# A change to a kernel

A Trainium2 kernel in raw Bass. Each change is traced through the code before it is run; then its result is given, and at the end why.

## The inputs

From the reference program:

~~~python
D_MODEL = 1024
BATCH = 1
SEQ = 512
DEPTH = 1
D_MIX = D_MODEL
D_POOL = D_MIX // 2
POOL_WINDOWS = (2, 4, 8, 16)
N_POOL_GROUPS = len(POOL_WINDOWS)
POOL_GROUP = D_POOL // N_POOL_GROUPS
D_SSM = D_MIX - D_POOL
SSM_GROUP = 16
N_SSM_GROUPS = D_SSM // SSM_GROUP
SSM_STATE = 64
N_DIR = 2
DT_MIN = 0.001
DT_MAX = 0.1
N_EXPERT_GROUPS = 4
EXPERTS_PER_GROUP = 8
TOP_K_IN_GROUP = 2
D_EXPERT = D_MODEL // 4
D_PLE = 256
RMS_EPS = 1e-6
kernel_name = 'hymba_pool_s5_hmoe_block'
F32 = jnp.float32
~~~

The reference program's inputs, by name, type and shape:

~~~text
x: float32 [1, 512, 1024]
p: float32 [1, 1, 512, 256]
g_mix: float32 [1, 1024]
w_in: float32 [1, 1024, 1024]
pool_w: float32 [1, 4, 128, 128]
pool_scale: float32 [1, 512]
ssm_a_re: float32 [1, 2, 32, 64]
ssm_a_im: float32 [1, 2, 32, 64]
ssm_log_dt: float32 [1, 2, 32]
ssm_b_re: float32 [1, 2, 32, 64, 16]
ssm_b_im: float32 [1, 2, 32, 64, 16]
ssm_c_re: float32 [1, 2, 32, 16, 64]
ssm_c_im: float32 [1, 2, 32, 16, 64]
ssm_d: float32 [1, 512]
glu_w: float32 [1, 512, 512]
glu_b: float32 [1, 512]
w_out: float32 [1, 1024, 1024]
g_ffn: float32 [1, 1024]
router_grp_w: float32 [1, 1024, 4]
router_grp_b: float32 [1, 4]
router_exp_w: float32 [1, 4, 1024, 8]
router_exp_b: float32 [1, 4, 8]
exp_w_gate: float32 [1, 4, 8, 1024, 256]
exp_w_up: float32 [1, 4, 8, 1024, 256]
exp_w_down: float32 [1, 4, 8, 256, 1024]
g_ple: float32 [1, 1024]
ple_gate_w: float32 [1, 1024, 1024]
ple_gate_b: float32 [1, 1024]
ple_proj_w: float32 [1, 256, 1024]
g_final: float32 [1024]
~~~

## The kernel

This version passes the check below. Parts that the changes do not touch are left out, as marked.

~~~python
from contextlib import ExitStack
import concourse.bass as bass
import numpy as np
from concourse import mybir
ALU = mybir.AluOpType
ACT = mybir.ActivationFunctionType
AX = mybir.AxisListType
F32 = mybir.dt.float32
I32 = mybir.dt.int32
P = 128
T = 512
DM = 1024
NT = T // P
# ... lines 14 to 22 left out
NCH = T // L
GB = 8
NB = G // GB
NG = 4
NEG = 8
NE = NG * NEG
# ... lines 29 to 31 left out
CAP = 64
HALF = CAP // 2
FIRST, HIGH, LOW = 8, 16, 8
NU = FIRST + HIGH + LOW // 2
# ... lines 36 to 42 stand in the diff
LOADS = 8
YBUF = 3
XBUF = 2
# ... lines 46 to 52 left out
def constants():
# ... lines 54 to 64 left out
    lower = np.broadcast_to(np.arange(NEG, 0, -1).astype(np.float32), (P, NEG))
    pair = (2 * (np.arange(NT)[None, :, None] * P + np.arange(P)[:, None, None])
# ... lines 67 to 73 stand in the diff
C_ID, C_TRI, C_ONE, C_EDGE, C_LOW, C_PAIR, C_HALF, C_TIE, C_NUM, C_PART, C_END = (
    0, 128, 256, 384, 448, 456, 464, 465, 466, 594, 618)
def at(t, parts, off, dims):
    p0, p1 = parts
    width = t.shape[1]
    return bass.AP(t, p0 * width + off, [[width, p1 - p0]] + [list(d) for d in dims])
# ... lines 80 to 85 left out
class Chain:
    def __init__(self, eng, sem):
        self.eng, self.sem, self.n = eng, sem, 0
    def do(self, ins):
        ins.then_inc(self.sem, 1)
        self.n += 1
        return self.n
    def settle(self):
        self.eng.wait_ge(self.sem, self.n)
def build(nc, A, out):
    ctx = ExitStack()
    with ctx:
# ... lines 98 to 105 left out
        ring = sb("ring", 12 * PIECE)
# ... lines 107 to 111 left out
        cst = sb("cst", C_END)
        rw = sb("rw", KC * (NG + NE))
# ... lines 114 to 116 left out
        logit = sb("logit", NT * (NG + NE))
# ... lines 118 to 131 left out
        bank = [ctx.enter_context(nc.psum_tensor(f"bank{k}", [P, 512], F32)) for k in range(8)]
# ... lines 133 to 162 left out
        M_XT, M_SG, M_HT, M_Y, M_XG = 0, 2048, 2304, 2560, 4096
# ... lines 164 to 170 stand in the diff
        for name, n in (("pr", NT * 32), ("pa", 2 * NT * 32), ("px", NT * 32), ("gm", NT), ("d4", NT * 4), ("e4", NT * 4), ("gs", NT), ("gp", NT),
# ... lines 172 to 199 left out
        ss_done, rms_root, rstd_done, turned_ps, ut_done = (
            sem(n) for n in ("ss_done", "rms_root", "rstd_done", "turned_ps", "ut_done"))
# ... lines 202 to 226 left out
        xg_ready = [sem(f"xg_ready{k}") for k in range(XBUF)]
        ys_stored = [sem(f"ys_stored{k}") for k in range(YBUF)]
        xT_ps, xT_sb, gu_ps, sg_sb, hg_sb, hT_ps, hT_sb, dn_ps, dn_sb = (
            sem(n) for n in ("xT_ps", "xT_sb", "gu_ps", "sg_sb", "hg_sb", "hT_ps", "hT_sb", "dn_ps", "dn_sb"))
# ... lines 231 to 236 left out
        ld_pairs = [sem(f"ld_pairs{t}") for t in range(NT)]
        comb, gate_ps, gate_in, gate_sb, gated, fin_done = (
            sem(n) for n in ("comb", "gate_ps", "gate_in", "gate_sb", "gated", "fin_done"))
        stored, half_root = sem("stored"), sem("half_root")
        again_dve, again_pe, again_act, again_in = scan_b, k_ps, zw_done, tbl_set
        AGAIN_DVE, AGAIN_PE, AGAIN_ACT, AGAIN_IN = NCH - 2, 6, 4, 16 * 2 * NT
        DVE_TILE, PE_TILE, ACT_TILE = 11, 4, 4
# ... lines 244 to 249 left out
        Y_BANK, A_BANK, P_BANK = (0, 1, 2, 4), (5, 6, 7), (2, 4, 2, 4)
# ... lines 251 to 259 left out
            return at(zbuf, ALL, Z_POOL + half * PW_ + PAD + col, [[1, n]])
# ... lines 261 to 278 stand in the diff
                AFTER.append(q)
        def place(u, k):
            found = []
            for n in range(members(u)):
                i = SPOT[ORDER.index((u, k, n))]
                found.append((ring, i * PIECE) if i < 12 else (big, (i - 12) * PIECE) if i < 16 else
                             (zbuf, (i - 16) * PIECE) if i < 18 else (h, (i - 18) * PIECE) if i < 20 else (ut, (i - 20) * PIECE))
# ... lines 286 to 292 stand in the diff
        O_SLOT, O_Y = 6 * PIECE, (NU - 3) % YBUF
# ... lines 294 to 304 left out
        def combined_rows(t, n):
            return 6 * t + 4 + n + 1 if t < EARLY else 6 * EARLY + 4 * (NT - EARLY) + 2 * (t - EARLY) + n + 1
# ... lines 307 to 327 left out
        def weights(eng, p, sorted_at):
            u, k, n = ORDER[p]
            to, w = place(u, k)[n], (wg_d, wu_d, wd_d)[k]
            if u < 2 and k < 2:
# ... lines 332 to 338 stand in the diff
            at_rank = {}
            def sorted_at(r):
                if not at_rank:
                    sp.wait_ge(sort_sb, LISTED)
                if r not in at_rank:
                    at_rank[r] = sp.value_load(at(order_i, (0, 1), r, [[1, 1]]), min_val=0, max_val=NE - 1)
                return at_rank[r]
            for t in range(NT):
                sp.dma_start(at(h, ALL, t * DM, [[1, DM]]), x_d[t * P:(t + 1) * P, :]).then_inc(ld_x[t], 16)
                if t == 1:
                    sp.dma_start(cst[:, :], A["consts"]).then_inc(ld_c, 16)
# ... lines 350 to 436 left out
            weights(sp, 18, sorted_at)
            sp.wait_ge(v_stored[1], 32)
            sp.wait_ge(xT_ps, 2)
            weights(sp, 19, sorted_at)
            def load_gate(half, done):
                sp.dma_start(at(ring, ALL, E_WPLE[half], [[512, KC], [1, 512]]),
                             dr(A["ple_gate_w"], half * 512, [[DM, P], [P * DM, KC], [1, 512]])).then_inc(done, 16)
# ... lines 444 to 451 stand in the diff
                if p == PPW_LOAD:
                    sp.wait_ge(gu_ps, 5)
                    sp.wait_ge(dn_ps, 3)
                    sp.dma_start(at(ring, ALL, E_PPW, [[DM, 2], [1, DM]]),
                                 dr(A["ple_proj_w"], 0, [[DM, P], [P * DM, 2], [1, DM]])).then_inc(ld_ppw, 16)
                sp.wait_ge(gu_ps if k < 2 else dn_ps, e + 1)
                weights(sp, p, sorted_at)
            sp.wait_ge(sort_sb, AUX)
            with sp.If(most(sp) > CAP):
                sp.wait_ge(dn_ps, NU)
# ... lines 462 to 469 left out
                sp.wait_ge(dn_ps, NU + NE * ROUNDS)
# ... lines 471 to 474 left out
        def _(act):
# ... lines 476 to 497 left out
            def x_root(t):
                act.wait_ge(ss_done, t + 1)
                act.activation(at(small, ALL, S_RS + t, [[1, 1]]), at(small, ALL, S_SS + t, [[1, 1]]), ACT.Sqrt,
                               bias=at(small, ALL, S_EPS, [[1, 1]]), scale=1.0 / DM).then_inc(rms_root, 1)
# ... lines 502 to 701 left out
            def silu(e):
                act.wait_ge(gu_ps, e + 1)
# ... lines 704 to 706 left out
            def y_out(e):
                act.wait_ge(dn_ps, e + 1)
# ... lines 709 to 717 left out
            def root(ss, rs, t, count):
                mean_root(at(h, ALL, t * DM, [[1, DM]]), sg_at(2 * t, DM), ss, t, ss_done)
                act.wait_ge(ss_done, NT + count)
                act.activation(at(small, ALL, rs + t, [[1, 1]]), at(small, ALL, ss + t, [[1, 1]]), ACT.Sqrt,
                               bias=at(small, ALL, S_EPS, [[1, 1]]), scale=1.0 / DM).then_inc(rms_root, 1)
            def sigmoid(n):
                act.wait_ge(gate_in, n + 1)
                act.activation(sg_at(n), sg_at(n), ACT.Sigmoid).then_inc(gate_sb, 1)
            def norm3(t):
                act.wait_ge(comb, combined_rows(t, 1))
                root(S_SS3, S_RS3, t, ROOT3[t])
            silu(0)
            for e in range(NU):
# ... lines 731 to 746 left out
                if e == 20:
                    norm3(0)
# ... lines 749 to 757 stand in the diff
            with act.If(most(act) > CAP):
                act.wait_ge(dn_sb, NU)
                with act.Fori(0, ROUNDS) as r:
                    with act.Fori(0, NE) as e:
                        turn = act.snap(r * NE + e + 1)
                        count = act.snap(turn + NU)
                        act.wait_ge(gu_ps, count)
                        act.activation(at(moe, (0, CAP), M_SG, [[1, DE]]), at(bank[1], (0, CAP), 0, [[1, DE]]),
                                       ACT.Silu).then_inc(sg_sb, 1)
                        act.wait_ge(dn_ps, count)
                        copy(at(moe, ALL, M_Y + O_Y * 512, [[1, 512]]), bank[4][:, :], dn_sb)
                for t in range(REDONE):
                    done = AGAIN_DVE + t * DVE_TILE
                    act.wait_ge(again_dve, done + 6)
                    mean_root(at(h, ALL, t * DM, [[1, DM]]), sg_at(2 * t, DM), S_SS3, t, again_act)
                    act.wait_ge(again_act, AGAIN_ACT + t * ACT_TILE + 1)
                    act.activation(at(small, ALL, S_RS3 + t, [[1, 1]]), at(small, ALL, S_SS3 + t, [[1, 1]]), ACT.Sqrt,
                                   bias=at(small, ALL, S_EPS, [[1, 1]]), scale=1.0 / DM).then_inc(again_act, 1)
# ... lines 776 to 781 stand in the diff
            def norm4(t):
                act.wait_ge(gated, 2 * (t + 1))
                root(S_SS4, S_RS4, t, ROOT4[t])
            def square_half(n, col):
                act.wait_ge(gated, n + 1)
                act.activation(sg_at(n), at(h, ALL, n * 512, [[1, 512]]), ACT.Square,
                               accum_out=at(small, ALL, col, [[1, 1]])).then_inc(ss_done, 1)
            norm3(2)
            norm4(0)
            norm4(1)
            norm3(NT - 1)
            sigmoid(4)
# ... lines 794 to 803 left out
            act.activation(at(small, ALL, S_RS4 + NT - 1, [[1, 1]]), at(small, ALL, S_SS4 + NT - 1, [[1, 1]]), ACT.Sqrt,
                           bias=at(small, ALL, S_HALF, [[1, 1]]), scale=1.0 / DM).then_inc(rms_root, 1)
        @block.vector
        def _(dve):
            own = Chain(dve, dve_step)
            def tt(o, a, b, op):
                return dve.tensor_tensor(o, a, b, op)
            def seq(ins):
                own.do(ins)
                own.settle()
            def inverse(col, n, count):
                dve.wait_ge(rms_root, count)
# ... lines 816 to 823 left out
            dve.memset(at(logit, ALL, 0, [[1, P]]), 0.0).then_inc(eps_set, 1)
# ... lines 825 to 1008 left out
            def pick(o, a, b, c, op0, op1):
                return dve.scalar_tensor_tensor(o, a, b, c, op0, op1)
# ... lines 1011 to 1062 left out
            def first_pair(t0, n):
# ... lines 1064 to 1066 left out
                for e in range(2):
                    got = pick(qv("X1", [[P, n], [1, CAP]], t0 * P + e * CAP), cv(C_NUM, [[0, n], [1, CAP]]), 1.0,
# ... lines 1069 to 1119 left out
            tt(last("d4", [[1, 4]], 4), l4, last("gm", [[0, 4]], 1), ALU.subtract).then_inc(d4_done, 1)
            one, four, eight = [[1, NT]], [[4, NT], [1, 4]], [[NEG, NT], [1, NEG]]
            tt(qv("df", one), qv("m2", one), qv("m1", one), ALU.subtract).then_inc(d4_done, 1)
# ... lines 1123 to 1139 left out
            x_out(0, xT_sb, 2, V_FB)
            for e in range(2):
                tt(qv("oh", [[P, 2 * NT], [1, CAP]], e * CAP), cv(C_NUM, [[0, 2 * NT], [1, CAP]]),
                   qv("r1", [[1, 2 * NT], [0, CAP]]), ALU.is_equal).then_inc(place_done, 1)
# ... lines 1144 to 1156 stand in the diff
                dve.tensor_scalar(o, table, 1, None, ALU.logical_shift_right).then_inc(done, 1)
# ... lines 1158 to 1160 left out
            seq(dve.tensor_scalar(at(tblw, ALL, 0, [[1, FIRST]]), bank[6][:, 0:FIRST], float(EMPTY), None, ALU.add))
            def indices(first, n):
                for k, parts in enumerate(((0, CAP), (CAP, P))):
# ... lines 1164 to 1170 left out
            def order():
# ... lines 1172 to 1176 left out
                dve.tensor_copy(at(logit, (0, NE), 0, [[1, P]]), at(bank[7], (0, NE), P, [[1, P]])).then_inc(sort_sb, 1)
# ... lines 1178 to 1182 left out
            def classes():
# ... lines 1184 to 1186 left out
                tt(at(rw, ALL, RW_E, [[NT + 1, EARLY], [1, NT]]), at(rw, ALL, RW_LAST, [[0, EARLY], [1, NT]]),
                   cv(C_NUM, [[1, EARLY], [0, NT]]), ALU.is_le).then_inc(sort_sb, 1)
            def positions():
# ... lines 1190 to 1198 left out
                own.do(dve.tensor_copy(at(rw, ALL, RW_G + NT, [[NT, EARLY], [1, NT]]),
                                       at(rw, ALL, RW_E, [[NT + 1, EARLY], [1, NT]])))
                dve.wait_ge(sort_ps, PLACED)
                own.do(dve.tensor_copy(at(rw, ALL, RW_X + NT, [[NT, EARLY], [1, NT]]),
                                       at(bank[7], ALL, PS_POS, [[NT + 1, EARLY], [1, NT]])))
                own.do(dve.tensor_copy(col(RW_N + 1, EARLY), at(bank[7], ALL, PS_POS + NT, [[NT + 1, EARLY]])))
                own.settle()
                seq(tt(col(RW_W, NT + rows), col(RW_X + NT, NT + rows), col(RW_X, NT + rows), ALU.subtract))
# ... lines 1207 to 1221 stand in the diff
                                ).then_inc(sort_sb, 1)
                for c, src in enumerate((S_ROOT2, S_V, S_V + NT)):
                    dve.tensor_copy(at(rw, ALL, RW_SRC + c, [[4, NT]]), at(small, ALL, src, [[1, NT]])).then_inc(sort_sb, 1)
                dve.tensor_scalar(at(rw, ALL, RW_SRC + 3, [[4, NT]]), tokens2, 0.5, None, ALU.mult).then_inc(sort_sb, 1)
            def inverted():
                dve.wait_ge(aux_moved, AUX_BACK)
                dve.tensor_copy(inv_i[:, :], at(rw, ALL, RW_PA + 3, [[4, NT]])).then_inc(sort_sb, 1)
# ... lines 1229 to 1238 left out
            def hidden(src, signal):
                for j in range(2):
                    tt(at(vrow, (j * CAP, j * CAP + CAP), 0, [[1, P]]), at(moe, (0, CAP), M_SG + j, [[2, P]]),
                       at(src, (CAP, P), j, [[2, P]]), ALU.mult).then_inc(signal, 1)
# ... lines 1243 to 1249 left out
            def step(e, between=None):
                if e != 1:
                    step_hidden(e)
                if between is not None:
                    gate(between)
                dve.wait_ge(hT_ps, e + 1)
                least(dve, dn_ps, e - 1)
                dve.tensor_copy(at(moe, ALL, M_HT + (e % 2) * P, [[1, P]]), bank[3][:, 0:P]).then_inc(hT_sb, 1)
                if e == 0:
                    order()
                    weights_and_slots()
                if e == 1:
                    x_step(1)
                elif e > 0 and e % 2 == 0 and e + 2 < NU:
                    x_step(e // 2 + 1)
                if e == P_ROWS + 1:
                    spread()
# ... lines 1267 to 1292 left out
            def pair_added(t, n, k):
                home, off = pairs_at(t)
                hv = at(h, ALL, t * DM + n * 512, [[1, 512]])
                return dve.scalar_tensor_tensor(hv, at(home, ALL, off + k * DM + n * 512, [[1, 512]]), scale_at(t, 1 + k), hv,
                                                ALU.mult, ALU.add)
            def scaled_sum(t, n):
                hv = at(h, ALL, t * DM + n * 512, [[1, 512]])
                return dve.tensor_scalar(hv, hv, scale_at(t, 0), None, ALU.mult)
            def pairs_added(t):
                dve.wait_ge(ld_pairs[t], 32)
                for n in range(2):
                    pair_added(t, n, 0).then_inc(comb, 1)
                    dve.wait_ge(comb, paired(t, n) + 1)
                    pair_added(t, n, 1).then_inc(comb, 1)
            def early_sum(t):
                pairs_added(t)
                for n in range(2):
                    dve.wait_ge(comb, paired(t, n) + 2)
                    scaled_sum(t, n).then_inc(comb, 1)
            def late_sum(t):
                for n in range(2):
                    hv = at(h, ALL, t * DM + n * 512, [[1, 512]])
                    dve.wait_ge(cmb_ps, 2 * (t - EARLY) + n + 1)
                    dve.wait_ge(comb, paired(t, n) + 2)
                    dve.scalar_tensor_tensor(hv, hv, scale_at(t, 0), bank[T_BANK[t][n]][:, :], ALU.mult, ALU.add
                                             ).then_inc(comb, 1)
# ... lines 1319 to 1321 left out
            def turned_g_ple(t):
                for n in range(2):
                    dve.wait_ge(turned_ps, KC + 1 + NT + 2 * t + n + 1)
                    gained(t, n).then_inc(ut_done, 1)
            def root3(t):
                inverse(S_RS3 + t, 1, NT + ROOT3[t])
            def gate_row(n):
                return dve.scalar_tensor_tensor(sg_at(n), bank[GT_BANK[n // 2][n % 2]][:, :], at(small, ALL, S_RS3 + n // 2, [[1, 1]]),
                                                at(ring, ALL, E_BP + n % 2 * 512, [[1, 512]]), ALU.mult, ALU.add)
            def gate(n):
                dve.wait_ge(gate_ps, n + 1)
                gate_row(n).then_inc(gate_in, 1)
# ... lines 1334 to 1344 left out
            def final(t):
                if t == 0:
# ... lines 1347 to 1353 stand in the diff
                    inverted()
                if e == 20:
                    early_sum(0)
                if e == 21:
                    turned_g_ple(0)
# ... lines 1359 to 1370 stand in the diff
                        turn = dve.snap(r * NE + e + 1)
                        twice = dve.snap(turn * 32)
                        count = dve.snap(turn + NU)
                        rows_count = dve.snap(turn * 2 + NU)
# ... lines 1375 to 1378 left out
                        x_out(0, xT_sb)
                        dve.wait_ge(sg_sb, count)
# ... lines 1381 to 1387 stand in the diff
                    for n in range(2):
                        for k in range(2):
                            again.do(pair_added(t, n, k))
                            again.settle()
                    for n in range(2):
                        again.do(scaled_sum(t, n))
                    for n in range(2):
                        dve.wait_ge(again_pe, AGAIN_PE + t * PE_TILE + n + 1)
                        again.do(gained(t, n))
                    dve.wait_ge(again_act, AGAIN_ACT + t * ACT_TILE + 2)
                    again.do(dve.reciprocal(at(small, ALL, S_RS3 + t, [[1, 1]]), at(small, ALL, S_RS3 + t, [[1, 1]])))
                    again.settle()
# ... lines 1400 to 1408 stand in the diff
            late_sum(3)
            gate(4)
            root4(0)
            root4(1)
            gate(5)
            turned_g_ple(3)
            root3(3)
            final(0)
            final(1)
            gate(6)
# ... lines 1419 to 1429 left out
        def _(pool):
            own = Chain(pool, pool_step)
            def seq(ins):
                own.do(ins)
                own.settle()
# ... lines 1435 to 1520 left out
            def gather(q):
                least(pool, xT_ps, 2 * (q - XBUF + 1))
                least(pool, xg_ready[q % XBUF], (q - 1) // XBUF * 16)
                rows_in(q % XBUF, gidx_all[:, q:q + 1], xg_ready[q % XBUF])
# ... lines 1525 to 1528 left out
            def fetch(t, done):
                home, off = pairs_at(t)
                for o, rows in ((at(home, ALL, off, [[1, 2 * DM]]), pair_rows), (at(h, ALL, t * DM, [[1, DM]]), v_d)):
                    pool.indirect_dma_start(o, None, rows, bass.IndirectOffsetOnAxis(ap=inv_i[:, t:t + 1], axis=0),
                                            bounds_check=T - 1, oob_is_err=False).then_inc(done, 16)
# ... lines 1534 to 1540 left out
            def slot_scale(i):
                pool.indirect_dma_start(at(wslot, ALL, 2 * i, [[1, 2]]), None, aux_d,
                                        bass.IndirectOffsetOnAxis(ap=tblw[:, NU - 2 + i:NU - 1 + i], axis=0),
                                        bounds_check=2 * T - 1, oob_is_err=False).then_inc(aux_moved, 16)
            gather(1)
            pool.wait_ge(tbl_ps, 1)
            seq(pool.memset(at(moe, ALL, M_XG, [[1, DM]]), 0.0))
            gather(2)
# ... lines 1549 to 1557 stand in the diff
                                   ).then_inc(aux_moved, 16)
                    by_position(0)
# ... lines 1560 to 1568 left out
                if e == 9:
                    pool.wait_ge(sort_sb, INVERTED)
                    pool.wait_ge(gu_ps, 5)
                    for t in range(NT):
                        pool.indirect_dma_start(at(ring, ALL, E_PIN + t * DPLE, [[1, DPLE]]), None, p_d,
                                                bass.IndirectOffsetOnAxis(ap=inv_i[:, t:t + 1], axis=0),
                                                bounds_check=T - 1, oob_is_err=False).then_inc(p_in, 16)
# ... lines 1576 to 1582 stand in the diff
                        if t == 1:
                            pool.wait_ge(pp_ps, 2 * NT)
                        fetch(t, ld_pairs[t])
            for k in range(YBUF):
                pool.wait_ge(ys_stored[k], 16 * len(range(k, NU - 2, YBUF)))
# ... lines 1588 to 1590 left out
            with pool.If(most(pool) > CAP):
# ... lines 1592 to 1597 left out
                with pool.Fori(0, ROUNDS) as r:
                    with pool.Fori(0, NE) as e:
# ... lines 1600 to 1605 left out
                        for k in range(2):
                            pool.dma_start(at(tblw, (k * CAP, (k + 1) * CAP), 0, [[1, NE]]),
                                           dr(tbl_d, place, [[NE, CAP], [1, NE]])).then_inc(o_tbl, 16)
# ... lines 1609 to 1615 left out
                        note(2).then_inc(o_turn, 1)
# ... lines 1617 to 1629 stand in the diff
                sg, hv = sg_at(n), at(h, ALL, n * 512, [[1, 512]])
# ... lines 1631 to 1633 left out
            for n in range(2 * EARLY):
# ... lines 1635 to 1639 left out
        def _(pe):
            def mm(o, a, b, start, stop, loose=False):
                return pe.matmul(o, a, b, start=start, stop=stop, skip_group_check=loose)
# ... lines 1643 to 1653 left out
            pe.transpose(bank[7][:, (NT - 1) * P:(NT - 1) * P + KC], at(vrow, (32, 32 + KC), 0, [[1, P]]),
                         at(cst, (32, 32 + KC), C_ID + 32, [[1, KC]])).then_inc(c_ps, 1)
# ... lines 1656 to 1786 left out
            def wout0_part(n, chunks):
                t, half = n // 2, n % 2
                for c in chunks:
                    got = mm(bank[A_BANK[n]][:, :], cat_rows(c, t),
# ... lines 1791 to 1874 left out
            def part(t):
                pe.wait_ge(ut_done, KC + 2 * (t + 1))
                for j in range(KC // 2):
                    for hh in range(2):
                        jj = j + hh * KC // 2
                        got = mm(bank[H_BANK[t]][hh * 64:hh * 64 + 36, 0:P], at(rw, ALL, jj * 36, [[1, 36]]),
                                 at(moe, ALL, M_XG + t % 2 * DM + jj * P, [[1, P]]), j == 0, j == KC // 2 - 1, True)
                got.then_inc(flat_ps, 1)
# ... lines 1883 to 1886 left out
            def logits(t):
                for j in range(KC):
                    if j % 4 == 0:
                        pe.wait_ge(ut_done, KC + 2 * (t + 1) if t < NA or j else KC + 2 * t + 1)
                    got = mm(bank[LOG_BANK[t]][:, 0:36], at(moe, ALL, M_XG + t % 2 * DM + j * P, [[1, P]]),
                             at(rw, ALL, j * 36, [[1, 36]]), j == 0, j == KC - 1)
                got.then_inc(log_ps, 1)
            def rank(part):
                pe.wait_ge(mask_done, part + 1)
                if part == 0:
# ... lines 1897 to 1900 left out
                    got = mm(bank[5][:, NT * NE:(NT + 1) * NE], at(cst, ALL, C_ONE, [[1, P]]),
                             at(moe, ALL, Q["px"] + NA * NE, [[1, NE]]), False, False, True)
                else:
                    mm(bank[5][:, NA * NE:NT * NE], at(cst, ALL, C_TRI, [[1, P]]), at(moe, ALL, Q["MS"] + NA * NE, [[1, NE]]),
                       False, False, True)
                    got = mm(bank[5][:, NT * NE:(NT + 1) * NE], at(cst, ALL, C_ONE, [[1, P]]),
                             at(moe, ALL, Q["MS"] + NA * NE, [[1, NE]]), False, True, True)
                got.then_inc(rank_ps, 1)
            def counted():
                for t in range(NT):
                    got = mm(bank[7][0:NE, 0:1], at(moe, ALL, Q["MS"] + t * NE, [[1, NE]]), at(cst, ALL, C_ONE, [[1, 1]]),
                             t == 0, t == NT - 1)
                got.then_inc(sort_ps, 1)
            def sorted_rows():
                pe.wait_ge(sort_sb, HOT)
                hot = at(rw, (0, NE), RW_HOT, [[1, SORTED]])
                mm(bank[7][0:1, 0:SORTED], at(cst, (0, NE), C_PAIR, [[1, 1]]), hot, True, True)
                mm(bank[7][0:1, NE:NE + SORTED], at(rw, (0, NE), RW_NUM, [[1, 1]]), hot, True, True)
                mm(bank[7][:, PS_LOW:PS_LOW + NE], at(cst, (0, NE), C_ONE, [[1, P]]), at(rw, (0, NE), RW_LOW, [[1, NE]]), True,
                   True)
# ... lines 1921 to 1929 stand in the diff
                pe.wait_ge(sort_sb, CLASSED)
                width = EARLY * (NT + 1)
                mm(bank[7][:, PS_POS:PS_POS + width], at(cst, ALL, C_TRI, [[1, P]]), at(rw, ALL, RW_E, [[1, width]]), True, False, True)
                for t in range(NT):
                    got = mm(at(bank[7], ALL, PS_POS + t + 1, [[NT + 1, EARLY], [1, NT - t]]), at(cst, ALL, C_ONE, [[1, P]]),
                             at(rw, ALL, RW_E + t, [[NT + 1, EARLY], [0, NT - t]]), False, t == NT - 1, True)
                got.then_inc(sort_ps, 1)
            def picked(t):
                pe.wait_ge(x1_done, 1 if t < NA else 2)
                pe.wait_ge(v_done, t + 1)
                for j in range(KC):
                    got = mm(bank[j // 4 * 6][:, (j % 4) * P:(j % 4 + 1) * P], at(h, ALL, t * DM + j * P, [[1, P]]),
                             at(moe, ALL, Q["X1"] + t * P, [[1, P]]), t == 0 and j % 4 == 0, t == NA, True)
                    if t == NA and j % 4 == 3:
                        got.then_inc(xT_ps, 1)
                if t == 1:
                    got.then_inc(pick_lo, 1)
# ... lines 1947 to 1977 left out
            def table():
                pe.wait_ge(place_done, 2)
                for n in range(2 * NT):
                    got = mm(bank[6][:, 0:NE], at(moe, ALL, Q["oh"] + n * P, [[1, P]]),
# ... lines 1982 to 1991 left out
            def proj(e, n):
# ... lines 1993 to 1995 left out
                for j in range(2):
                    got = mm(bank[PP_BANK[n % 2]][:, :], rv(E_PPT + j * T + t * P, P),
                             rv(E_PPW + j * DM + half * 512, 512), j == 0, j == 1)
                got.then_inc(pp_ps, 1)
            def combined(t):
                pe.wait_ge(sort_sb, SPREAD)
                pe.wait_ge(dn_sb, NU)
                for n in range(2):
                    parts = (n * CAP, (n + 1) * CAP)
                    for i, x in enumerate((NU - 2, NU - 1)):
                        got = mm(bank[T_BANK[t][n]][:, :], spread_at(i, t, parts), at(moe, parts, M_Y + x % YBUF * 512, [[1, 512]]),
# ... lines 2007 to 2014 left out
            def gate_up(k, odd, gate_w, up_w, dst, rows=0, between=None):
                for j in range(KC):
# ... lines 2017 to 2020 left out
                    for n, both in enumerate((gate_w, up_w)):
                        for i, w in enumerate(both):
                            lo = n * CAP + i * HALF
# ... lines 2024 to 2029 left out
            def down(k, both, dst):
                for j in range(2):
                    for n in range(2):
                        for i, w in enumerate(both):
                            lo = n * CAP + i * HALF
# ... lines 2035 to 2038 left out
            def x_step(q):
                pe.wait_ge(xg_ready[q % XBUF], (q + 1) // XBUF * 16)
                least(pe, xT_sb, 2 * q)
                x_rows(q % XBUF)
            def gu_step(e, between=None):
                pe.wait_ge(gu_ready[e % LOADS], landed(e, 2))
                least(pe, hg_sb, 2 * (e - 1))
                gate_up(e // 2 % 2, e % 2, place(e, 0), place(e, 1), 1 + e % 2, e // 2 * 2 + 2,
                        between).then_inc(gu_ps, 1)
# ... lines 2048 to 2051 left out
            def down_step(e):
                pe.wait_ge(hT_sb, e + 1)
                pe.wait_ge(down_ready[e % LOADS], landed(e, 1))
                least(pe, dn_sb, e - 1)
                down(e % 2, place(e, 2), 4 + e % 2).then_inc(dn_ps, 1)
# ... lines 2057 to 2063 left out
            def gate(n):
                t, half = n // 2, n % 2
                done = KC + 2 * NT + 2 * t + 1
                gate_products(t, half, (ut_done, done), (ut_done, done + 1)).then_inc(gate_ps, 1)
# ... lines 2068 to 2072 left out
            def turned_h(t):
                for n in range(2):
# ... lines 2075 to 2081 stand in the diff
                    pe.wait_ge(gate_in, t + 1)
                turned_h(t)
# ... lines 2084 to 2091 left out
            for e in range(1, NU):
# ... lines 2093 to 2098 left out
                if e % 2 == 0 and e + 2 < NU:
# ... lines 2100 to 2103 left out
                    if e - 1 in EARLY_AT:
                        pe.wait_ge(gate_in, 2 * EARLY_AT.index(e - 1) + 2)
# ... lines 2106 to 2111 left out
                if e + 1 < NU:
                    gu_step(e + 1)
                if e == 1:
# ... lines 2115 to 2124 stand in the diff
                pe.wait_ge(gate_in, 2 * REDONE)
                with pe.Fori(0, ROUNDS) as r:
                    with pe.Fori(0, NE) as e:
                        turn = pe.snap(r * NE + e + 1)
                        count = pe.snap(turn + NU)
                        x_count = pe.snap(turn * 2 + NU)
# ... lines 2131 to 2135 left out
                        pe.wait_ge(xT_sb, x_count)
                        pe.wait_ge(o_w, dma48)
                        gate_up(0, 0, ((ring, O_SLOT),) * 2, ((ring, O_SLOT + PIECE),) * 2, 1).then_inc(gu_ps, 1)
                        pe.wait_ge(hg_sb, h_count)
                        h_rows().then_inc(hT_ps, 1)
                        pe.wait_ge(hT_sb, count)
                        down(0, ((ring, O_SLOT + 2 * PIECE),) * 2, 4).then_inc(dn_ps, 1)
                pe.wait_ge(dn_sb, NU + NE * ROUNDS)
                pe.wait_ge(o_turn, 1 + NE * ROUNDS + 2)
                for t in range(REDONE):
                    done = AGAIN_DVE + t * DVE_TILE
                    for n in range(2):
                        pe.wait_ge(again_dve, done + 5 + n)
# ... lines 2149 to 2155 stand in the diff
            turned_h(2)
            gate(4)
            combined(NA)
            gate(5)
            turned_h(NA)
            gate(6)
            gate(7)
_INS = ["x", "p", "g_mix", "w_in", "pool_w", "pool_scale", "ssm_a_re", "ssm_a_im", "ssm_log_dt", "ssm_b_re",
# ... lines 2164 to 2181 left out
~~~

## The check

Each version is built for the chip and then run in the instruction-level simulator with its race detector on. The run must end, and the outputs must be finite and agree with the reference within bounds. A version can fail by a data race, a semaphore race, a deadlock, NaN or inf, wrong values, a read of memory that it has not written, or a refusal by the build. The simulator fills memory that was never written with NaN and refuses most reads of bytes that still belong to an earlier tile.

## Change 1, to the kernel above

~~~diff
--- before.py
+++ after.py
@@ -36,7 +36,7 @@
 SORTED = HIGH + LOW
 EARLY = 3
 REDONE = 2
-DONE = (15, 21, 25)
+DONE = (13, 18, 23)
 ROUNDS = T // CAP
 PIECE = 2048
 NPIECE = 22
@@ -67,7 +67,7 @@
             + np.arange(2)[None, None, :]).reshape(P, 2 * NT).astype(np.float32)
     half = (np.arange(P) // CAP).astype(np.float32)[:, None]
     tie = np.where((np.arange(P) >= FIRST) & (np.arange(P) < NE), -np.arange(P), -1.0e6).astype(np.float32)[:, None]
-    unit = [FIRST + r if r < HIGH else FIRST + HIGH + (r - HIGH) // 2 for r in range(SORTED)]
+    unit = [FIRST + LOW // 2 + r if r < HIGH else FIRST + (r - HIGH) // 2 for r in range(SORTED)]
     part = np.broadcast_to(np.array([sum(u > d for d in DONE) for u in unit], np.float32), (P, SORTED))
     return np.ascontiguousarray(np.concatenate([ident, tri, ones, edge, lower, pair, half, tie, count, part], 1),
                                 np.float32)
@@ -164,7 +164,8 @@
         Z_SSM, Z_POOL = 0, NB * T
         RW_TF, RW_KEY, RW_POS, RW_HOT, RW_NUM, RW_MOST, RW_AUX, RW_TOK = 0, 32, 56, 64, 96, 97, 112, 256
         RW_LOWS, RW_LOW, RW_E, RW_LAST, RW_X, RW_G, RW_N, RW_W, RW_P = 98, 128, 160, 176, 180, 200, 220, 224, 240
-        RW_LACK, RW_FLAG, RW_SRC, RW_PA = 244, 246, 64, 264
+        RW_LACK, RW_FLAG, RW_SRC, RW_PA = 244, 247, 64, 264
+        RW_AHEAD, RW_TOP, RW_RANK, RW_STEP = 99, 100, 108, 109
         PS_LOW, PS_POS = 256, 304
         Q = {"oh": M_XG, "X1": M_XT + DM}
         q = 2 * DM
@@ -261,18 +262,18 @@
         PP_BANK = (0, 6)
         P_ROWS, P_PROJ = 12, (13, 15, 17, 19)
         T_BANK, GT_BANK = ((0, 6), (0, 6), (6, 7), (4, 5)), ((7, 0), (7, 0), (6, 7), (4, 5))
-        EARLY_AT, FETCHED_AT = (21, 25), (17, 22)
+        EARLY_AT, FETCHED_AT = (21, 23), (17, 20, 24)
         H_BANK, LOG_BANK = (0, 2, 4, 2), (1, 3, 5, 2)
         ROOT3, ROOT4 = (5, 6, 7, 10), (8, 9, 11, 12)
         def members(u):
-            return 2 if u >= FIRST + HIGH else 1
+            return 2 if FIRST <= u < FIRST + LOW // 2 else 1
         def early_pieces(u):
             return [(u, k, i) for k in (0, 1) for i in range(members(u))]
         def late_pieces(u):
             return [(u, 2, i) for i in range(members(u))]
         ORDER = early_pieces(0) + [x for u in range(NU - 1) for x in early_pieces(u + 1) + late_pieces(u)] + late_pieces(NU - 1)
         SPOT, AFTER = list(range(NPIECE)), [None] * NPIECE
-        KEPT = {10: 10, 11: 11, 16: 36, 17: 36, 0: 40, 1: 40, 2: 40, 3: 40, 18: 38, 5: 47, 20: 56, 19: 57, 21: 57, 4: 87}
+        KEPT = {10: 10, 11: 11, 16: 30, 17: 30, 0: 40, 1: 40, 2: 40, 3: 40, 18: 58, 5: 60, 20: 55, 4: 60}
         for q in range(3 * NE):
             if len(SPOT) < 3 * NE and q < KEPT.get(SPOT[q], 3 * NE):
                 SPOT.append(SPOT[q])
@@ -286,7 +287,7 @@
             return (found * 2)[:2]
         def landed(u, per):
             return 16 * per * sum(members(v) for v in range(u % LOADS, u + 1, LOADS))
-        G_LOAD, PPW_LOAD = (65, 67), 34
+        G_LOAD, PPW_LOAD = (70, 72), 34
         E_PPW, E_PIN, E_PPT = 10 * PIECE, 11 * PIECE, 11 * PIECE + NT * DPLE
         NA = NT - 1
         E_WPLE = (0, 2 * PIECE)
@@ -332,7 +333,7 @@
                 eng.dma_start(at(to[0], ALL, to[1], [[DE, KC], [1, DE]]),
                               w[u].rearrange("(j p) f -> p j f", p=P)).then_inc(gu_ready[u], 16)
                 return
-            e = u if u < FIRST else sorted_at(u - FIRST if u < FIRST + HIGH else 2 * (u - FIRST) - HIGH + n)
+            e = u if u < FIRST else sorted_at(HIGH + 2 * (u - FIRST) + n if members(u) == 2 else u - FIRST - LOW // 2)
             load_piece(eng, e, k, to, gu_ready[u % LOADS] if k < 2 else down_ready[u % LOADS])
         @block.sync
         def _(sp):
@@ -444,8 +445,8 @@
             for p in range(NPIECE, 3 * NE):
                 e, k, _ = ORDER[AFTER[p]]
                 if p == G_LOAD[0]:
-                    sp.wait_ge(gu_ps, 16)
-                    sp.wait_ge(dn_ps, 14)
+                    sp.wait_ge(gu_ps, 12)
+                    sp.wait_ge(dn_ps, 11)
                     load_gate(0, ld_wple)
                 if p == G_LOAD[1]:
                     load_gate(1, ld_wple1)
@@ -749,9 +750,9 @@
                 if e == 22:
                     sigmoid(0)
                     sigmoid(1)
+                if e == 22:
+                    norm3(1)
                 if e == 24:
-                    norm3(1)
-                if e == 26:
                     sigmoid(2)
                     sigmoid(3)
             act.wait_ge(sort_sb, AUX)
@@ -776,6 +777,7 @@
                     for n in range(2):
                         act.wait_ge(again_dve, done + 10 + n)
                         act.activation(sg_at(2 * t + n), sg_at(2 * t + n), ACT.Sigmoid).then_inc(again_act, 1)
+                act.wait_ge(again_dve, AGAIN_DVE + REDONE * DVE_TILE + 6)
             with act.Else():
                 pass
             warm(1)
@@ -1144,13 +1146,23 @@
             def by_expert(off, n, t=rw):
                 return at(t, (0, NE), off, [[1, n]])
             dve.wait_ge(sort_ps, COUNTED)
+            numbers = by_expert(C_NUM + FIRST, SORTED, cst)
+            key, hot, ahead = by_expert(RW_KEY, SORTED), by_expert(RW_HOT, SORTED), by_expert(RW_LOW, SORTED)
             own.do(dve.tensor_copy(by_expert(RW_NUM, 1), by_expert(0, 1, bank[7])))
             own.do(pick(by_expert(RW_POS, 1), by_expert(0, 1, bank[7]), float(NE), by_expert(C_TIE, 1, cst), ALU.mult, ALU.add))
-            own.do(pick(by_expert(RW_KEY, SORTED), by_expert(NT * NE + FIRST, SORTED, bank[5]), float(NE),
-                        by_expert(C_NUM + FIRST, SORTED, cst), ALU.mult, ALU.subtract))
+            own.do(pick(key, by_expert(NT * NE + FIRST, SORTED, bank[5]), -float(NE), numbers, ALU.mult, ALU.add))
+            own.do(dve.tensor_scalar(ahead, numbers, by_expert(C_TIE, 1, cst), 0.0, ALU.add, ALU.is_lt))
             own.settle()
-            seq(dve.tensor_scalar(by_expert(RW_KEY, SORTED), by_expert(RW_KEY, SORTED), by_expert(RW_POS, 1), None, ALU.is_gt))
-            seq(dve.tensor_reduce(by_expert(RW_POS, 1), by_expert(RW_KEY, SORTED), AX.X, ALU.add))
+            own.do(dve.max(by_expert(RW_TOP, LOW), key))
+            own.do(dve.tensor_scalar(hot, key, by_expert(RW_POS, 1), 0.0, ALU.add, ALU.is_lt))
+            own.settle()
+            own.do(dve.tensor_reduce(by_expert(RW_RANK, 1), hot, AX.X, ALU.add))
+            own.do(pick(key, key, by_expert(RW_TOP + LOW - 1, 1), ahead, ALU.is_lt, ALU.mult))
+            own.settle()
+            seq(dve.tensor_reduce(by_expert(RW_AHEAD, 1), key, AX.X, ALU.add))
+            seq(tt(by_expert(RW_STEP, 1), by_expert(RW_RANK, 1), by_expert(RW_AHEAD, 1), ALU.subtract))
+            seq(pick(by_expert(RW_STEP, 1), by_expert(RW_RANK, 1), float(HIGH), by_expert(RW_STEP, 1), ALU.is_ge, ALU.mult))
+            seq(tt(by_expert(RW_POS, 1), by_expert(RW_STEP, 1), by_expert(RW_AHEAD, 1), ALU.add))
             own.do(dve.tensor_scalar(by_expert(RW_HOT, SORTED), by_expert(C_NUM, SORTED, cst), by_expert(RW_POS, 1), None,
                                      ALU.is_equal))
             def tokens(o, table, done):
@@ -1207,15 +1219,15 @@
                 seq(tt(at(rw, ALL, RW_W, [[NT, EARLY + 1], [1, NT]]), at(rw, ALL, RW_W, [[NT, EARLY + 1], [1, NT]]),
                        at(rw, ALL, RW_N, [[1, EARLY + 1], [0, NT]]), ALU.add))
                 own.do(tt(col(RW_X, NT + rows), col(RW_G + NT, NT + rows), col(RW_G, NT + rows), ALU.subtract))
-                for k in range(2):
+                for k in range(EARLY):
                     own.do(dve.tensor_scalar(at(rw, (0, 1), RW_LACK + k, [[1, 1]]), at(rw, (0, 1), RW_N + 1 + k, [[1, 1]]),
                                              float(P * (k + 1)), float(T), ALU.is_lt, ALU.mult))
                 own.settle()
-                own.do(tt(at(rw, (0, 1), RW_LACK, [[1, 1]]), at(rw, (0, 1), RW_LACK, [[1, 1]]),
-                          at(rw, (0, 1), RW_LACK + 1, [[1, 1]]), ALU.max))
+                own.do(tt(at(rw, (0, 1), RW_LACK, [[1, 2]]), at(rw, (0, 1), RW_LACK, [[1, 2]]),
+                          at(rw, (0, 1), RW_LACK + 2, [[1, 2]]), ALU.max))
                 seq(tt(col(RW_W, NT + rows), col(RW_W, NT + rows), col(RW_X, NT + rows), ALU.mult))
                 own.do(tt(at(flag, (0, 1), 0, [[1, 1]]), at(rw, (0, 1), RW_LACK, [[1, 1]]),
-                          at(rw, (0, 1), RW_FLAG, [[1, 1]]), ALU.max))
+                          at(rw, (0, 1), RW_LACK + 1, [[1, 1]]), ALU.max))
                 peak(col(RW_P), at(rw, ALL, RW_W, [[1, NT], [NT, EARLY + 1]]), ALU.add)
                 dve.tensor_copy(pos_i[:, :], col(RW_P)).then_inc(sort_sb, 1)
                 dve.tensor_copy(at(rw, ALL, RW_AUX + 1, [[4, NT], [2, 2]]), at(rw, ALL, RW_P, [[1, NT], [0, 2]])
@@ -1347,7 +1359,7 @@
                     dve.wait_ge(ld_fin, FIN_IN)
                 scaled(t, 0, DM).then_inc(fin_done, 1)
             for e in range(NU):
-                step(e, {22: 1, 26: 3}.get(e))
+                step(e, {22: 1, 24: 3}.get(e))
                 if e == 2:
                     positions()
                 if e == 9:
@@ -1359,12 +1371,13 @@
                     root3(0)
                     dve.wait_ge(ld_bias, BIAS_IN)
                     gate(0)
-                if e == 24:
+                if e == 22:
                     early_sum(1)
-                if e == 25:
+                if e == 23:
                     turned_g_ple(1)
                     root3(1)
                     gate(2)
+            early_sum(2)
             with dve.If(most(dve) > CAP):
                 with dve.Fori(0, ROUNDS) as r:
                     with dve.Fori(0, NE) as e:
@@ -1381,7 +1394,7 @@
                         hidden(bank[1], hg_sb)
                         dve.wait_ge(hT_ps, count)
                         dve.tensor_copy(at(moe, ALL, M_HT, [[1, P]]), bank[3][:, 0:P]).then_inc(hT_sb, 1)
-                dve.wait_ge(again_in, AGAIN_IN + 32 * REDONE)
+                dve.wait_ge(again_in, AGAIN_IN + 32 * EARLY)
                 again = Chain(dve, again_dve)
                 again.n = AGAIN_DVE
                 for t in range(REDONE):
@@ -1400,9 +1413,14 @@
                     for n in range(2):
                         dve.wait_ge(again_pe, AGAIN_PE + t * PE_TILE + 3 + n)
                         again.do(gate_row(2 * t + n))
+                for n in range(2):
+                    for k in range(2):
+                        again.do(pair_added(REDONE, n, k))
+                        again.settle()
+                for n in range(2):
+                    again.do(scaled_sum(REDONE, n))
             with dve.Else():
                 pass
-            early_sum(2)
             turned_g_ple(2)
             root3(2)
             pairs_added(3)
@@ -1549,9 +1567,9 @@
             pool.wait_ge(idx_done, 6)
             pool.wait_ge(slot_done, 1)
             for e in range(NU - 2):
-                if e % 2 == 0 and 0 < e and e // 2 + XBUF < NU // 2:
-                    gather(e // 2 + XBUF)
                 scatter(e)
+                if e % 2 == 0 and e // 2 + XBUF + 1 < NU // 2:
+                    gather(e // 2 + XBUF + 1)
                 if e == 3:
                     pool.wait_ge(sort_sb, AUX)
                     pool.dma_start(dr(aux_d, 0, [[4, P], [4 * P, NT], [1, 4]]), at(rw, ALL, RW_AUX, [[4, NT], [1, 4]])
@@ -1576,7 +1594,7 @@
                 if e == 11:
                     slot_scale(0)
                     slot_scale(1)
-                for t in range(REDONE):
+                for t in range(EARLY):
                     if e == FETCHED_AT[t]:
                         for k in range(YBUF):
                             pool.wait_ge(ys_stored[k], 16 * len(range(k, DONE[t] + 1, YBUF)))
@@ -1617,13 +1635,12 @@
                 for x in (NU - 2, NU - 1):
                     pool.memset(at(moe, ALL, M_Y + x % YBUF * 512, [[1, 512]]), 0.0).then_inc(o_turn, 1)
                 pool.wait_ge(gate_sb, 2 * REDONE)
-                for t in range(REDONE):
+                pool.wait_ge(comb, combined_rows(REDONE, 1))
+                for t in range(EARLY):
                     fetch(t, again_in)
                 pool.wait_ge(again_act, AGAIN_ACT + REDONE * ACT_TILE)
             with pool.Else():
                 pass
-            pool.wait_ge(dn_ps, 26)
-            fetch(2, ld_pairs[2])
             pool.wait_ge(gate_ps, 2 * REDONE)
             fetch(3, ld_pairs[3])
             def gated_sum(n):
@@ -1921,9 +1938,9 @@
                 pe.transpose(bank[7][0:NE, P:2 * P], at(rw, ALL, RW_TF, [[1, NE]]), ident).then_inc(sort_ps, 1)
             def permuted():
                 pe.wait_ge(sort_sb, TURNED)
-                mm(bank[7][:, 0:HIGH], at(logit, (0, NE), 0, [[1, P]]), at(rw, (0, NE), RW_HOT, [[1, HIGH]]), True, True)
+                mm(bank[7][:, LOW // 2:NU - FIRST], at(logit, (0, NE), 0, [[1, P]]), at(rw, (0, NE), RW_HOT, [[1, HIGH]]), True, True)
                 for lo in range(0, P, HALF):
-                    got = mm(bank[7][lo:lo + HALF, HIGH:HIGH + LOW // 2], at(logit, (0, NE), lo // CAP * CAP, [[1, HALF]]),
+                    got = mm(bank[7][lo:lo + HALF, 0:LOW // 2], at(logit, (0, NE), lo // CAP * CAP, [[1, HALF]]),
                              at(rw, (0, NE), RW_HOT + HIGH + lo // HALF % 2, [[2, LOW // 2]]), True, True)
                 got.then_inc(sort_ps, 1)
             def positions():
@@ -2075,7 +2092,7 @@
                     pe.wait_ge(comb, combined_rows(t, n))
                     turned_half(t, n).then_inc(turned_ps, 1)
             def early_turned(t):
-                pe.wait_ge(xT_sb, 24 if t == 0 else NU)
+                pe.wait_ge(xT_sb, EARLY_AT[t] + 3)
                 if t == 0:
                     pe.wait_ge(pp_done, 2 * NT)
                 else:
@@ -2115,10 +2132,10 @@
                     positions()
                 if e == P_ROWS:
                     p_rows()
+                down_step(e)
                 if e in EARLY_AT:
                     pe.wait_ge(ld_wple1, WPLE1_IN)
                     gate(2 * EARLY_AT.index(e) + 1)
-                down_step(e)
             pe.wait_ge(slot_done, 1)
             pe.wait_ge(sort_sb, AUX)
             with pe.If(most(pe) > CAP):
@@ -2149,7 +2166,7 @@
                         turned_half(t, n).then_inc(again_pe, 1)
                     for n in range(2):
                         gate_products(t, n, (again_dve, done + 7), (again_dve, done + 8)).then_inc(again_pe, 1)
-                pe.wait_ge(again_dve, AGAIN_DVE + REDONE * DVE_TILE)
+                pe.wait_ge(again_dve, AGAIN_DVE + REDONE * DVE_TILE + 6)
             with pe.Else():
                 pass
             pe.wait_ge(gate_in, 2 * REDONE)
~~~

### Trace

1. Hunks in order.
 - `DONE`: (13, 18, 23).
 - `unit`: low pairs become units 8..11, high experts units 12..27.
 - `RW_FLAG` moves to 247; new `RW_AHEAD`, `RW_TOP`, `RW_RANK`, `RW_STEP` sit at 99..109 of `rw`.
 - `EARLY_AT`, `FETCHED_AT` change; the latter gets a third entry.
 - `members`: two for units 8..11. `KEPT`: new limits for spots 16, 17, 18, 5, 20, 4; entries for 19 and 21 dropped.
 - `G_LOAD` (70, 72), waiting on `gu_ps` 12 and `dn_ps` 11. `weights`: new expert index.
 - ACT: `norm3(1)` at 22, sigmoids at 24, a new `again_dve` wait.
 - DVE: new ranking in `rw`, three lack tests, earlier sums, a redo of tile 2.
 - Pool: `gather` after `scatter` and one earlier; `fetch(2)` inside the loop.
 - PE: `permuted` columns swapped, `early_turned` waits, `down_step` ahead of `gate`.

2. Ranking. `key` is now e - 32·count and `RW_POS` is 32·count - p, so `hot` counts experts ahead of p, as before. `dve.max` writes 8 values at 100..107; `RW_TOP + LOW - 1` = 107 is the eighth largest key, so `is_lt` marks the 16 high experts. `ahead` keeps those with a smaller index. For rank >= 16, `RW_STEP` = rank - ahead, giving `RW_POS` = rank; otherwise `RW_POS` = ahead. Experts 0..7 get rank 24, which matches no column 0..23. Each dependent pair has `settle` or `seq` between. The DRAIN alone would not protect a read after a write, by the Trainium skill's "VectorE: DVE Perf Modes"; here the semaphore waits do. The numbers are right.

3. Does the scratch damage other data? `ahead` covers 128..151 of `rw`, the later `RW_LOW`. The code that fills `RW_LOW` is left out. Columns 99..109 end below `RW_AUX` at 112. The lack test uses 244..246 plus flag 247: the two-wide max gives max(l0, l2) and max(l1, flag), and the last max joins them. `RW_PA` at 264 is clear of these columns.

4. Units and columns. Low unit 8 + j reads sorted entries 16 + 2j + n, since `HIGH + 2 * (u - FIRST) + n` does that; high unit 12 + r reads r. `permuted` puts low in columns 0..3 and high in 4..19. These agree with `unit`.

5. Gather moved. At e = 0, `gather(3)` needs `xT_ps` >= 4, which is `x_step(1)`; at e = 2, `gather(4)` needs 6, which is `x_step(2)`; at e = 20, `gather(13)` needs 24. PE reaches each without a later scatter, given three y slots. `gather(4)` now precedes the `sort_sb` AUX wait at e = 3; the `idx_done` 6 and `slot_done` 1 waits stand before the loop, but the increments are left out, so this remains unproved.

6. Load order under new `members`. Positions 0..22 cover early(0) through late(6). Then u = 7 takes 23..27, u = 8 takes 28..33, u = 9 takes 34..39, u = 10 takes 40..45, and u = 11 takes 46..49. From u = 12, early(u+1) takes 50 + 3(u-12) and the next, and late(u) takes 52 + 3(u-12). The last is 95, so 96 pieces.

7. Spots by hand, from `if len(SPOT) < 3 * NE and q < KEPT.get(SPOT[q], 3 * NE)`.
 - q 0..9 append 22..31; q 10, 11 stop; q 12..21 append 32..41; q 22..35 append 42..55.
 - q 36, 37 (spots 16, 17, limit 30) stop.
 - q 38 (spot 18, limit 58) appends 56; q 39, 40, 41 append 57, 58, 59.
 - q 42..45 (spots 0..3) stop.
 - q 46..55 append 60..69. q 56 is spot 18 again, and 56 < 58, so it appends 70. q 57 (spot 19) appends 71.
 - q 70 then stops spot 18.

8. Spots 0..3 end with positions 42..45: early(11) second matrices and late(10). `gu_ps` 12 and `dn_ps` 11 cover them, so `load_gate` into pieces 0..3 is ordered.

9. Spot 18. Its last occupant is position 70. With u = 18, early(19) is 68, 69 and 70 is late(18): the down weights of unit 18. `place` maps spot 18 to `(h, (i - 18) * PIECE)`, that is `h` columns 0..2047. Who else writes there? `fetch(t, done)` writes `at(h, ALL, t * DM, [[1, DM]])`; for t = 0 that is columns 0..1023.

10. When does `fetch(0)` issue? `FETCHED_AT[0]` is 17. Pool passes `scatter(17)`, then the `ys_stored` waits of `DONE[0]` = 13: k = 0 needs 80, k = 1 needs 80, k = 2 needs 64. These concern units up to 13. For t = 0 there is no `pp_ps` wait, and `fetch` has no wait of its own. The body of `scatter` is left out, but its data is unit 17's output, so it implies about `dn_ps` 18. `down_step(18)` is what raises `dn_ps` to 19, and it reads `h` 0..2047 through `place(18, 2)`.

11. Could another printed edge order them? Load 70 waits for `AFTER[70]` = 56, an early(15) piece, so `gu_ps` 16; the weights may thus already lie in `h` or be in flight when `fetch(0)` writes. `gather(11)` at e = 16 needs `xT_ps` 20, so `x_step(9)`, in PE's pass 16, earlier than `down_step(18)`. `gather(12)` comes only at e = 18, after the fetch. No printed wait that Pool passes before `fetch(0)` reaches `dn_ps` 19. The DMA write and the PE read, and also SP's load of position 70, are unordered. DMAs on different queues have no order without a completion semaphore, as the Trainium skill's "DMA: Bandwidth & Descriptors" states.

12. Was the old limit harmless? With 18: 38, q 38 stopped, so its last occupant was early(13), consumed by `gu_ps` 14, well before pool's pass 17. The new limit removes that margin.

13. Spot 19 has no limit now. Its chain runs 19, 39, 57, 71, 81, 91; position 91 is late(25), in `h` 2048..4095. `fetch(2)` at e = 24 writes 2048..3071, after `scatter(24)` and stores through unit 23. `down_step(25)` is likewise not waited for. The former `pool.wait_ge(dn_ps, 26)` was removed. This is a second conflict of the same kind.

14. Lack tests. Three counts against 128, 256, 384 choose the fallback; in the fallback tile 2 is fetched again under `again_in` with 32 * EARLY, which matches three fetches of two DMAs. The added six `again` steps match the + 6 waits of ACT and PE. No stall appears.

15. Weighing. The ranking and columns hold. The first fault met is the write of `fetch(0)` over the down weights of unit 18 in `h`, followed by `fetch(2)` over those of unit 25. Damaged values could follow, but the race detector should see the unordered accesses first. The remaining doubt lies in the left-out body of `scatter`, which would have to wait one unit beyond its own data. The forecast is a data race.

Verdict before the run: it fails with a data race (chance of passing: 12 in 100).

### Result

The version failed with a data race.

~~~text
RaceCondition: Single-core race (core 0)
WRITE(h) without proper synchronization with prior op WRITE(h) that updates down_ready2 to 64, but this WRITE only waited on down_ready2 >= 48. Both are SDMA packets (numbered per (queue, engine) ring, over the whole run, in the order their producers registered them): prior is packets on HWDGE queue of SP (qSPDynamicHW) engines 0,1,2,3,4,5,6,7,8,9,10,11,12,13,14,15 (#156 on engine 0); current is packets on SWDGE queue 0 (qPoolDynamic) engines 0,1,2,3,4,5,6,7,8,9,10,11,12,13,14,15 (#47 on engine 0): different DMA queues, and nothing but a waited semaphore orders packets across queues. Remedy: w [cut]
Prior Instruction I-495 :  SP DMACopy wait:S[gu_ps]>=16 out=[dt.float32@h_set:[[4096, 128], [1, 2048]], R64[SP_bcreg0_lo:SP_bcreg0_hi]] in=[dt.float32@in_exp_w_down_dram_set:R[SP_tmp_467][[2048, 128], [1, 2048]], R64[SP_bcreg0_lo:SP_bcreg0_hi]] queue=qSPDynamicHW mode=Copy oob_is_err=True cce_op=AluOpType.bypass single_packet=False ant_dge_precooked=True  update:S[down_ready2]+=16
Current Instruction I-3062 :  PL DMACopy out=[dt.float32@h_set:[[4096, 128], [1, 1024]]] in=[dt.float32@v_d_set:[[1024, 512], [1, 1024]], dt.int32@inv_i_set:[[4, 128], [1, 1]], R[Pool_val_511_3060]] queue=qPoolDynamic mode=Copy oob_is_err=False cce_op=AluOpType.bypass single_packet=False ant_dge_precooked=False  update:S[ld_pairs0]+=16
~~~

## Trying a fix

Steps 9 to 11 found this fault: I-495 is load 70 (spot 18, `gu_ps` 16), I-3062 is `fetch(0)` waiting only for `down_ready2` 48 of 64. Step 13's spot 19 needs a bound too; the dropped spot 21 bound returns as a precaution.

~~~diff
--- before.py
+++ after.py
@@ -274,5 +274,5 @@
         ORDER = early_pieces(0) + [x for u in range(NU - 1) for x in early_pieces(u + 1) + late_pieces(u)] + late_pieces(NU - 1)
         SPOT, AFTER = list(range(NPIECE)), [None] * NPIECE
-        KEPT = {10: 10, 11: 11, 16: 30, 17: 30, 0: 40, 1: 40, 2: 40, 3: 40, 18: 58, 5: 60, 20: 55, 4: 60}
+        KEPT = {10: 10, 11: 11, 16: 30, 17: 30, 0: 40, 1: 40, 2: 40, 3: 40, 18: 56, 19: 57, 21: 57, 5: 60, 20: 55, 4: 60}
         for q in range(3 * NE):
             if len(SPOT) < 3 * NE and q < KEPT.get(SPOT[q], 3 * NE):
~~~

Spots 18 and 19 now end at positions 56 and 57, both pieces of unit 15, read by `gu_ps` 16, before `fetch(0)` at 17 and `fetch(2)` at 24. Positions up to 69 keep their spots; 70 to 95 cycle over eight spots, each load waiting on a unit already due, so no deadlock is expected. The left-out `pairs_at` and Pool's earlier `gather` and `fetch` calls may still hide a second race. Chance of passing: 66 in 100.

The patched version passed the check.

The pass shows that with these bounds the reported race, which is that of spot 18, is gone; it was not run on a chip. Spot 18 gives up load 70 but keeps load 56, which the change had added. Spots 19 and 21 give up all the longer reuse that the change gave them. The bound on spot 21 could only matter for accesses in left-out lines, no printed line needs it, and no run tested it or the bound on spot 19 alone. Pool could instead wait for `dn_ps` 19 before `fetch(0)` and for `dn_ps` 26 before `fetch(2)`. By the printed lines that would order the same accesses and keep the reuse, but it was not run.

## Why change 1 failed

The rule is that of the Trainium skill's "DMA: Bandwidth & Descriptors": a Pool DMA's write is ordered after an SP DMA's write only by a wait, direct or through a chain of waits, on a semaphore that shows the SP DMA complete. Sharing a queue would not replace that wait, and here the two queues differ. Before the change, limit 38 made position 38, an early piece of unit 13, the last one in spot 18. Spot 19 had limit 57, and `fetch(2)` stood behind a wait for `dn_ps` 26. A chip could lose fetched rows or down weights (not run).

The trace in hindsight. The forecast was right. Steps 7 to 11 decided it and hold. The message confirms the pair of load and fetch that step 11 names, and settles step 15's doubt: no left-out line ordered Pool behind that load. Step 10's "about `dn_ps` 18" rested on the left-out `scatter`. Step 13's second fault, position 91 under `fetch(2)`, is not named by the message and was never run alone. In the patched version spot 19 ends at position 57. That version keeps the moved `gather(4)` and passed, so step 5's doubt brought no failure.

To carry over. When a table of buffer lifetimes changes, run the allocation loop to each shared spot's last occupant, then check that the next writer is ordered, directly or through other waits, after that occupant's last reader, which must itself have waited for the load.
